# Two-layer trunk with recurrent and convolution mixers and product-key expert layers

A Trainium2 kernel in Tile, and a series of changes to it. Each change is traced through the code, then its result is given.

The kernel pushes one list of `Item` objects through `run_stream`, which at step n traces `prep` of a later item, `split` of the next, `post` of the previous one, and `pre` and `pe` of item n. The weights of `dense_item`, `z_item` and `v_item` arrive by `nc.sync.dma_start` into tiles of tag "raw"; a `z_item` first transposes its tile on VectorE into tag "ut", and `split_w` makes a rounded `hi` on ScalarE and a remainder `lo` on VectorE or GpSimd. `mm3` multiplies the two parts against the activations in `rnd8` on TensorE. Each ring of loads is primed once, up to six steps before its first item, and a further load is traced when an item of that ring has been read. Slot reuse within each tag and the order in which the code puts work on the engine queues decide what waits for what.

## The inputs

The reference program's inputs, by name, type and shape:

~~~text
x_prompt: float32 [1, 256, 1024]
x_sample: float32 [1, 32, 1024]
c_prompt: float32 [1, 1024]
c_sample: float32 [1, 1024]
state_lru_h: float32 [1, 1, 1024]
state_lru_conv: float32 [1, 1, 3, 1024]
state_dwconv: float32 [1, 1, 30, 1024]
ada_w: float32 [2, 1024, 6144]
ada_b: float32 [2, 6144]
norm_mix: float32 [2, 1024]
norm_ffn: float32 [2, 1024]
norm_final: float32 [1024]
lru_w_in: float32 [1, 1024, 2048]
lru_b_in: float32 [1, 2048]
lru_conv_w: float32 [1, 4, 1024]
lru_conv_b: float32 [1, 1024]
lru_gate_a_w: float32 [1, 8, 128, 128]
lru_gate_a_b: float32 [1, 1024]
lru_gate_x_w: float32 [1, 8, 128, 128]
lru_gate_x_b: float32 [1, 1024]
lru_lambda: float32 [1, 1024]
lru_w_out: float32 [1, 1024, 1024]
lru_b_out: float32 [1, 1024]
cf_w_pw1: float32 [1, 1024, 2048]
cf_b_pw1: float32 [1, 2048]
cf_dw_w: float32 [1, 31, 1024]
cf_dw_b: float32 [1, 1024]
cf_ln_g: float32 [1, 1024]
cf_ln_b: float32 [1, 1024]
cf_w_pw2: float32 [1, 1024, 1024]
cf_b_pw2: float32 [1, 1024]
peer_w_q: float32 [2, 1024, 2048]
peer_k1: float32 [2, 128, 128]
peer_k2: float32 [2, 128, 128]
peer_u: float32 [2, 16384, 1024]
peer_v: float32 [2, 16384, 1024]
~~~

## The kernel

This version passes the check below. Parts that the changes do not touch are left out, as marked.

~~~python
import math
from contextlib import ExitStack
import concourse.bass as bass
import concourse.tile as tile
from concourse import mybir
from concourse.masks import make_identity
from concourse._compat import with_exitstack
F32 = mybir.dt.float32
F32R = mybir.dt.float32r
I32 = mybir.dt.int32
U32 = mybir.dt.uint32
AF = mybir.ActivationFunctionType
ALU = mybir.AluOpType
AX = mybir.AxisListType
PSUM = bass.MemoryType.PSUM
DRAM = bass.MemoryType.DRAM
P = 128
D = 1024
C = 8
NP = 256
NS = 32
T = NP + NS
NE = 16384
NKEY = 128
HEADS = 8
TOPK = 16
ET = NE // P
EPS = 1e-6
LRU_C = 8.0
CW = 31
NEG = -3.0e38
RUN = [TOPK // (i + 1) for i in range(TOPK)]
OFF = [sum(RUN[:i]) for i in range(TOPK)]
NCAND = sum(RUN)
BIG = ET * NP
NB = 2
@with_exitstack
def trunk_kernel(ctx: ExitStack, tc: tile.TileContext, I: dict, O: list):
    nc = tc.nc
    ctx.enter_context(tc.manual_schedule())
    V, S, G, TE = nc.vector, nc.scalar, nc.gpsimd, nc.tensor
    const = ctx.enter_context(tc.tile_pool(name="const", bufs=1))
    bigp = ctx.enter_context(tc.tile_pool(name="bigp", bufs=1))
    strm = ctx.enter_context(tc.tile_pool(name="strm", bufs=2))
    work = ctx.enter_context(tc.tile_pool(name="work", bufs=2))
    psA = ctx.enter_context(tc.tile_pool(name="psA", bufs=4, space=PSUM))
    psB = ctx.enter_context(tc.tile_pool(name="psB", bufs=4, space=PSUM))
    drp = ctx.enter_context(tc.tile_pool(name="drp", bufs=1, space=DRAM))
    big = bigp.tile([P, BIG], F32, name="big")
    rnd = [bigp.tile([P, C * T], F32R, name=f"rnd{i}") for i in range(2)]
    NSCR = 3840
    scr = bigp.tile([P, NSCR], F32, name="scr")
    xsave = drp.tile([P, C * T], F32, name="xsave")
    hsave = drp.tile([P, D], F32, name="hsave")
    def bview(off, n):
        return big[:, off:off + n]
    def bank(acc=False):
        if acc:
            return psA.tile([P, 512], F32, tag="acc", name="acc")
        return psB.tile([P, 512], F32, tag="b", name="b")
    ident = const.tile([P, P], F32, name="ident")
    make_identity(nc, ident)
    ones = const.tile([P, P], F32, name="ones")
    V.memset(ones, 1.0 / D)
    eps = const.tile([P, 1], F32, name="eps")
    dummy = const.tile([P, 1], F32, name="dummy")
    V.memset(eps, EPS)
    one1 = const.tile([P, 1], F32, name="one1")
    V.memset(one1, 1.0)
    iota = const.tile([P, P], F32, name="iota")
    G.iota(iota, [[1, P]], base=0, channel_multiplier=0, allow_small_or_imprecise_dtypes=True)
    offs = const.tile([P, TOPK], F32, name="offs")
    for i in range(TOPK):
        G.memset(offs[:, i:i + 1], float(OFF[i]))
    dmask = const.tile([P, 32], F32, name="dmask")
# ... lines 76 to 83 left out
    def flat(name):
        ap = I[name]
        return ap.rearrange(" ".join("abcdef"[:len(ap.shape)]) + " -> (" + " ".join("abcdef"[:len(ap.shape)]) + ")")
    def fvec(name, lo=0, n=None, key=None):
        ap = flat(name)
        n = ap.shape[0] if n is None else n
        vec(key or name, ap[lo:lo + n].rearrange("(r p) -> r p", p=P), n // P)
    fvec("c_prompt")
    fvec("c_sample")
# ... lines 93 to 100 left out
    vecT = const.tile([P, nvt * P], F32, name="vecT")
    vec_rows = {}
    def load_vec(b, eng):
# ... lines 104 to 107 left out
        for name, ap, rows in vec_items:
            lo, hi = max(r0, b * P), min(r0 + rows, (b + 1) * P)
            if lo < hi:
                eng.dma_start(rt[lo - b * P:hi - b * P], ap[lo - r0:hi - r0])
            r0 += rows
    def finish_vec(b):
        pt = bank()
        TE.transpose(pt[:, :P], vec_rows[b], ident)
        V.tensor_copy(vecT[:, b * P:(b + 1) * P], pt[:, :P])
    def vc(name, j=0, n=1):
        return vecT[:, vcol[name] + j:vcol[name] + j + n]
    GRP = ((0, 0, NP), (1, NP, T))
    def v8(off, w=T):
        return bview(off, C * w).rearrange("p (c t) -> p c t", c=C)
    class Item:
        def __init__(self, load, pe, prep=None, split=None, post=None, pre=None, tpe=2.9, use=(0, 0, 0),
                     ring=("raw", 3)):
            self.load, self.pe, self.prep, self.split, self.post, self.pre = load, pe, prep, split, post, pre
            self.tpe, self.use = tpe, use
            self.ring = ring
            self.extra = []
            self.post_first = False
    class Thread:
        def __init__(self, ops, group=None):
            self.ops, self.pos, self.last, self.step, self.group = ops, 0, None, -1, group
    items = []
    threads = []
    budget = {"V": 0.0, "S": 0.0, "G": 0.0}
    CAP = {"V": 2.6, "S": 2.6, "G": 2.0}
    rate = {"next": 0}
    def run_threads(n):
        started = {}
        for th in list(threads):
            if th.group is not None:
                k = started.get(th.group[0], 0)
                if k >= th.group[1]:
                    continue
                started[th.group[0]] = k + 1
            while th.pos < len(th.ops):
                op = th.ops[th.pos]
                eng, cost, fn = op[:3]
                if eng == "R":
                    if n < rate["next"]:
                        break
                    rate["next"] = max(rate["next"], n) + cost
                    th.pos += 1
                    continue
                if eng == "C":
                    if not fn():
                        break
                    th.pos += 1
                    continue
                hop = op[3] if len(op) > 3 else (0 if eng == th.last or th.last is None else 1)
                if n < th.step + hop:
                    break
                if eng in budget:
                    if budget[eng] < min(cost, CAP[eng]):
                        break
                    budget[eng] -= cost
                else:
                    for e in budget:
                        budget[e] += cost
                fn()
                th.last, th.step = eng, n
                th.pos += 1
            if th.pos == len(th.ops):
                threads.remove(th)
                if th.group is not None:
                    started[th.group[0]] -= 1
    def drain_threads():
        while threads:
            for e in budget:
                budget[e] = 1e9
            run_threads(drain_threads.n)
            drain_threads.n += 8
        for e in budget:
            budget[e] = 0.0
        rate["next"] = 0
    drain_threads.n = 1 << 30
    def run_stream():
        N = len(items)
        rings, first = {}, {}
        for k, main in enumerate(items):
            for it in [main] + main.extra:
                rings.setdefault(it.ring, []).append(it)
                first.setdefault(it.ring, k)
        def load_next(ring):
            if rings[ring]:
                rings[ring].pop(0).load()
        def stage(k, what):
            if not 0 <= k < N:
                return
            it = items[k]
            f = getattr(it, what)
            if f is not None:
                f()
            last = "prep" if it.prep is not None else "split" if it.split is not None else "pe"
            if what == last:
                load_next(it.ring)
            for e in it.extra:
                f = getattr(e, what)
                if f is not None:
                    f()
                if what == "pe":
                    load_next(e.ring)
        for n in range(-4, N + 1):
            for r, k in first.items():
                if n == max(k - 6, -4):
                    for _ in range(r[1]):
                        load_next(r)
            early = 0 <= n - 1 < N and items[n - 1].post_first
            if early:
                stage(n - 1, "post")
            stage(n + 2, "prep")
            stage(n + 1, "split")
            if not early:
                stage(n - 1, "post")
            stage(n, "pre")
            if not 0 <= n < N:
                continue
            stage(n, "pe")
            it = items[n]
            for e, u in zip("VSG", it.use):
                budget[e] = min(CAP[e], budget[e] + it.tpe + sum(x.tpe for x in it.extra) - u)
            run_threads(n)
    def split_w(src, pool_lo=False):
        hi = strm.tile([P, 1024], F32R, tag="hi", name="hi", bufs=3)
        lo = strm.tile([P, 1024], F32R, tag="lo", name="lo", bufs=2)
        S.copy(hi, src)
        (G if pool_lo else V).tensor_tensor(lo, src, hi.bitcast(F32), op=ALU.subtract)
        return hi, lo
    def mm3(ps, w, a, n):
        k = 0
        for wi, ais in ((0, (0, 1)), (1, (0,))):
            for c in range(C):
                for ai in ais:
                    TE.matmul(ps, w[wi][:, c * P:(c + 1) * P], a[ai][:, c, :n], start=(k == 0), stop=(k == 3 * C - 1))
                    k += 1
    rnd8 = [r.rearrange("p (c t) -> p c t", c=C) for r in rnd]
    def raw_tile():
        return strm.tile([P, 1024], F32, tag="raw", name="raw", bufs=3)
    def dense_item(w_ap, fc, post, pre=None, perm=False, pool=False):
        st = {}
        col = w_ap[:, fc * P:(fc + 1) * P]
        def load():
            st["raw"] = raw_tile()
            r3 = st["raw"].rearrange("p (c f) -> p c f", c=C)
            if perm:
                for q in range(4):
                    nc.sync.dma_start(r3[32 * q:32 * q + 32],
                                      col[q * 256:(q + 1) * 256].rearrange("(b d) f -> d b f", d=32))
            else:
                nc.sync.dma_start(r3, col.rearrange("(c p) f -> p c f", p=P))
        def split():
            st["w"] = split_w(st["raw"], pool)
        def pe():
            st["ps"] = bank()
            mm3(st["ps"][:, :T], st["w"], rnd8, T)
        return Item(load, pe, split=split, post=lambda: post(st["ps"]), pre=pre, tpe=3.2,
                    use=(0, 1.3, 2.4) if pool else (1.2, 1.3, 0))
    scT = const.tile([P, C, 32], F32, name="scT")
    V.memset(scT, 0.0)
    adaT = [const.tile([P, 2, 48], F32, name=f"adaT{l}") for l in range(2)]
    ring_pos = {}
    def ada_unit(l, u, ring, pre=None, now=False):
        st = {}
        out = []
        for k in range(C):
            pos = ring_pos[ring[0]] = ring_pos.get(ring[0], -1) + 1
            def load(k=k, pos=pos):
                st[k] = bview(ring[1] + pos % ring[2] * 1024, 1024)
                nc.sync.dma_start(st[k], I["ada_w"][l, k * P:(k + 1) * P, u * D:(u + 1) * D])
            def pe(k=k):
                if k == 0:
                    st["ps"] = bank(True)
                for j in range(2):
                    g = k % 2 * 2 + j
                    TE.matmul(st["ps"][32 * g:32 * g + 32, :], scT[:, k, :], st[k][:, j * 512:(j + 1) * 512],
                              start=(k < 2), stop=(k >= C - 2))
            out.append(Item(load, pe, tpe=0.5, ring=(ring[0], ring[2]), pre=pre if k == 0 else None))
        def tr(m):
            def f():
                TE.transpose(st["ps"][:, m * P:(m + 1) * P], st["row", m % 2], ident)
            return f
        def cp(m):
            def f():
                row = st["row", m % 2] = work.tile([P, P], F32, tag="vrow", name="arow")
                S.copy(row, st["ps"][:, m * P:(m + 1) * P])
            return f
        def fin():
            src = st["ps"].rearrange("p (m r h w) -> p r h m w", m=4, r=2, h=2)
            b = vc("ada_b", l * 48 + u * 8, 8).rearrange("p (h m) -> p h m", h=2)
            for g in range(2):
                dst = adaT[l][:, g, u * 8:(u + 1) * 8].rearrange("p (h m) -> p h m", h=2)
                V.tensor_tensor(dst, src[:, 0, :, :, g], b, op=ALU.add)
                V.tensor_tensor(dst, src[:, 1, :, :, g], dst, op=ALU.add)
        def post():
            if now:
                for m in range(4):
                    cp(m)()
                    tr(m)()
                fin()
            else:
                threads.append(Thread([("S", 0.2, cp(0)), ("S", 0.2, cp(1)), ("P", 0.15, tr(0)), ("P", 0.15, tr(1)),
                                       ("S", 0.2, cp(2)), ("S", 0.2, cp(3)), ("P", 0.15, tr(2)), ("P", 0.15, tr(3)),
                                       ("V", 0.4, fin)]))
        out[-1].post = post
        return out
    def ada(l, g, which, c):
        return adaT[l][:, g, which * 8 + c:which * 8 + c + 1]
    def ada8(l, g, which):
        return adaT[l][:, g, which * 8:which * 8 + 8]
# ... lines 320 to 322 left out
    def sqrt_ahead():
        S.activation(dummy, eps, AF.Sqrt)
# ... lines 325 to 334 left out
    modA = const.tile([P, 2, C], F32, name="modA")
    def mod_scale(l, gname, sc):
        for g, lo, hi in GRP:
            V.scalar_tensor_tensor(modA[:, g], ada8(l, g, sc), 1.0, vc(gname, l * C, C), op0=ALU.add, op1=ALU.mult)
    def sample_mod(l, x8, r, out8, sh, lo=NP):
        bc = [P, C, NS]
        o = out8[:, :, lo:lo + NS]
        G.tensor_tensor(o, x8[:, :, NP:T], r.unsqueeze(1).to_broadcast(bc), op=ALU.mult)
        G.tensor_tensor(o, o, modA[:, 1].unsqueeze(2).to_broadcast(bc), op=ALU.mult)
        G.tensor_tensor(o, o, ada8(l, 1, sh).unsqueeze(2).to_broadcast(bc), op=ALU.add)
    def split_hi(src8, c, lo=0, hi=T):
        S.copy(rnd8[0][:, c, lo:hi], src8[:, c, lo:hi])
    def split_lo(src8, c, lo=0, hi=T):
        V.tensor_tensor(rnd8[1][:, c, lo:hi], src8[:, c, lo:hi], rnd8[0][:, c, lo:hi].bitcast(F32), op=ALU.subtract)
    def staggered(*stages):
        for k in range(C + max(d for d, _ in stages)):
            for d, f in stages:
                if 0 <= k - d < C:
                    f(k - d)
    def norm0(h8):
# ... lines 355 to 358 left out
        def sample(c):
            S.activation(h8[:, c, NP:T], h8[:, c, NP:T], AF.Identity, bias=ada(0, 1, 0, c), scale=modA[:, 1, c:c + 1])
        staggered((0, prompt), (0, sample), (1, lambda c: split_hi(h8, c)), (2, lambda c: split_lo(h8, c)))
    def to_blocks(fn, dst8, src8, c, lo, hi):
        q, bh = c // 2, c % 2
        for b4 in range(4):
            i0 = slice(32 * b4, 32 * b4 + 32)
            fn(dst8[32 * q:32 * q + 32, 4 * bh + b4, lo:hi], src8[i0, c, lo:hi], b4, i0)
    shp = const.tile([P, 2, C], F32, name="shp")
# ... lines 368 to 398 left out
    def rows_out(cols, n, dst_list):
        pt = bank()
        TE.transpose(pt[:n, :P], cols, ident)
        ot = work.tile([P, P], F32, tag="vrow", name="orow")
# ... lines 403 to 406 left out
    eidx = work.tile([P, NS], U32, name="eidx", bufs=1)
    gsel = work.tile([P, NS], F32, name="gsel", bufs=1)
    zs = work.tile([P, NS], F32, name="zs", bufs=1)
    smx = work.tile([P, 2 * HEADS + 2], F32, name="smx", bufs=1)
    gz = big.rearrange("p (i t) -> p i t", t=NP)
    HK = HEADS * TOPK
    def peer_items(l, st, x8, sq8, hT8, hp8, rep8, ada_list):
        U, VV = I["peer_u"], I["peer_v"]
# ... lines 415 to 417 left out
        def keys():
            kr = [scr[:, 3072 + i * P:3072 + (i + 1) * P] for i in range(2)]
            pt = {}
            def load():
                for i, n in enumerate(("peer_k1", "peer_k2")):
                    nc.sync.dma_start(kr[i], I[n][l])
# ... lines 424 to 430 left out
        def begin():
# ... lines 432 to 434 left out
            def hi(b):
                S.activation(rnd8[0][:, b, :NP], hp8[:, b, :NP], AF.Identity, bias=shp[:, 0, b:b + 1])
            def lo(b):
                V.scalar_tensor_tensor(rnd8[1][:, b, :NP], hp8[:, b, :NP], shp[:, 0, b:b + 1],
                                       rnd8[0][:, b, :NP].bitcast(F32), op0=ALU.add, op1=ALU.subtract)
# ... lines 440 to 452 left out
                def f():
                    pt = st["hp", half] = bank()
                    for c in range(4):
                        TE.transpose(pt[:, c * P:(c + 1) * P], rep8[0][:, half * 4 + c].rearrange("p a t -> p (a t)"),
                                     ident)
                return f
            def ev(half):
                def f():
                    S.copy(hs[:, half * 512:(half + 1) * 512], st["hp", half])
                    if half == 1:
                        nc.sync.dma_start(hsave, hs)
# ... lines 464 to 469 left out
        NH = 2 * HEADS + 2
        NA = NH * TOPK
# ... lines 472 to 486 left out
        def wq_post(h, half):
            def post(ps):
                k = 2 * h + half
                q = scr[:, 1152 + half * T:1152 + (half + 1) * T]
                sc = scr[:, 1728 + half * 256:1728 + half * 256 + 256].rearrange("p (a k) -> p a k", a=2)
                S.copy(q, ps[:, :T])
                def scores():
                    pt = st["sc", k] = bank()
                    for tt in range(2):
                        TE.matmul(pt[:, tt * P:(tt + 1) * P], q[:, tt * P:(tt + 1) * P], kT[:, half],
                                  start=True, stop=True)
                    if k == 0:
                        st["ss"] = bank(True)
                    j = h // 2
                    o = (half * 2 + h % 2) * P
                    TE.matmul(st["ss"][32 * j:32 * j + 32, o:o + P], q[:, NP:T], kT[:, half], start=True, stop=True)
                def ev():
                    S.copy(sc.rearrange("p a k -> p (a k)"), st.pop(("sc", k))[:, :2 * P])
                def top():
                    top16(*[(vals[half][:, tt * HEADS + h], idxs[half][:, tt * HEADS + h], sc[:, tt])
                            for tt in range(2)])
                ops = [("P", 0.7, scores), ("S", 0.35, ev), ("V", 1.4, top)]
                if k == 15:
                    ops += [("S", 0.5, lambda: S.copy(ssc.rearrange("p i h k -> p (i h k)"), st.pop("ss")))]
                    for i in range(2):
                        ops.append(("V", 1.4, lambda i=i: top16(
                            *[(vals[i][:, 2 * HEADS + hl], idxs[i][:, 2 * HEADS + hl], ssc[:, i, hl])
                              for hl in range(2)])))
                    ops.append(("V", 0, start_select))
                threads.append(Thread(ops))
# ... lines 517 to 562 left out
                def f():
                    for r, lim in lims:
                        for a in hh:
                            V.scalar_tensor_tensor(tmp[:, a], pos[:, a], float(lim),
                                                   dl[:, a, r:r + 1].to_broadcast(bc), op0=ALU.is_ge, op1=ALU.mult)
                        for a in hh:
                            V.tensor_tensor(dst[:, a], dst[:, a], tmp[:, a], op=ALU.add)
# ... lines 570 to 602 left out
                def f():
                    pt = st["slot", tt] = bank()
                    for n, a in enumerate((i1, i2, sv)):
                        TE.transpose(pt[:, n * P:(n + 1) * P],
                                     a[:, tt * HEADS:(tt + 1) * HEADS].rearrange("p h k -> p (h k)"), ident)
                return f
            def ev(tt):
                def f():
                    pt = st.pop(("slot", tt))
                    S.copy(slotT[:, :, tt * P:(tt + 1) * P], pt[:, :3 * P].rearrange("p (n t) -> p n t", n=3))
# ... lines 613 to 622 left out
        def start_select():
            threads.append(Thread(select_ops()))
# ... lines 625 to 671 left out
        def z_item(i):
            s = {}
            def load():
                s["raw"] = raw_tile()
                r3 = s["raw"].rearrange("p (e d) -> p e d", e=4)
                rows = U[l, i * P:(i + 1) * P]
                for q in range(4):
                    nc.sync.dma_start(r3[32 * q:32 * q + 32],
                                      rows[:, q * 256:(q + 1) * 256].rearrange("(eb ee) d -> ee eb d", eb=4))
            def prep():
                s["ut"] = strm.tile([P, 1024], F32, tag="ut", name="ut", bufs=2)
                V.transpose(s["ut"].rearrange("p (b e n) -> p e b n", b=8, e=4),
                            s["raw"].rearrange("p (e b n) -> p e b n", e=4, b=8))
            def split():
                pool_lo = lo_on_pool(i)
                it.use = (1.5, 1.3, 2.4) if pool_lo else (2.6, 1.3, 0)
                s["w"] = split_w(s["ut"], pool_lo)
            def pe():
                if i % 2 == 0:
                    st["zb"] = bank()
                mm3(st["zb"][:, (i % 2) * NP:(i % 2 + 1) * NP], s["w"], rnd8, NP)
            def post():
                ps = st["zb"].rearrange("p (i t) -> p i t", i=2)
                nt = st["nt"]
                dst = gz[:, i - 1:i + 1, :]
                if nt < NP:
                    S.activation(dst[:, :, nt:], ps[:, :, nt:], AF.Gelu_apprx_tanh)
                if nt:
                    S.activation(ps[:, :, :nt], ps[:, :, :nt], AF.Gelu_apprx_tanh)
                    V.tensor_tensor(dst[:, :, :nt], ps[:, :, :nt], dst[:, :, :nt], op=ALU.mult)
                st["nz"] = i + 1
            it = Item(load, pe, prep=prep, split=split, post=post if i % 2 else None, tpe=2.9)
            return it
        hs_v = scr[:, 2 * D:3 * D]
        lz = scr[:, 2 * D:3 * D].rearrange("p (s t) -> p s t", s=NS)
# ... lines 707 to 737 left out
                    g = 2 * (s % 2) + half
                    TE.matmul(st["sps"][32 * g:32 * g + 32, :], lz[:, s], gt[:, half * 512:(half + 1) * 512],
                              start=(s < 2), stop=(s >= NS - 2))
            ops = [("R", 1.6, None), ("G", 0.1, ga), ("P", 0.9, mm, 3)]
            if s == NS - 1:
                ops += fin["sample"]
            return ops
        acc = [[None, None], [None, None]]
        wsp = {}
        def v_item(i):
            s = {}
            def load():
                s["raw"] = raw_tile()
                nc.sync.dma_start(s["raw"], VV[l, i * P:(i + 1) * P])
            def split():
                if i == 0:
                    assert st["nt"] == NP
                if i % 2 == 0 and i:
                    split_gz()
                s["w"] = split_w(s["raw"])
            def split_gz():
                o = (i // 2 % 4) * 2 * NP
                w = wsp[i // 2] = [r[:, o:o + 2 * NP] for r in rnd]
                src = gz[:, i:i + 2, :].rearrange("p i t -> p (i t)")
                S.copy(w[0], src)
                V.tensor_tensor(w[1], src, w[0].bitcast(F32), op=ALU.subtract)
            def pe():
                if i == 0:
                    for tt in range(2):
                        for half in range(2):
                            acc[tt][half] = bank(True)
                w = wsp[i // 2]
                order = [(b, aa, tt) for b, aa in ((0, (0, 1)), (1, (0,))) for tt in range(2)]
                if i == ET - 1:
                    order.sort(key=lambda o: o[2])
                for b, aa, tt in order:
                    if True:
                        c0 = (i % 2) * NP + tt * P
                        for a in aa:
                            for half in range(2):
                                TE.matmul(acc[tt][half], w[a][:, c0:c0 + P], s["w"][b][:, half * 512:(half + 1) * 512],
                                          start=(i == 0 and a == 0 and b == 0), stop=(i == ET - 1 and b == 1))
            return Item(load, pe, split=split, pre=split_gz if i == 0 else None, tpe=2.72, use=(1.5, 1.3, 0))
        out = []
        ada_list = list(ada_list)
        for i in range(ET):
            z = z_item(i)
            if i == 0:
                z.pre = begin
            out.append(z)
            if 1 <= i <= HEADS:
                for half in range(2):
                    out.append(dense_item(I["peer_w_q"][l], 2 * i - 2 + half, wq_post(i - 1, half), perm=True,
                                          pool=True))
            elif i:
                z.extra = ada_list[:1 + i % 2]
                del ada_list[:1 + i % 2]
        assert not ada_list
        for i in range(ET):
            out.append(v_item(i))
        return out, acc, fin
    def sample_out(l, st, x8, tm, done):
        s = {}
        sq, r = scr[:, 0:C * NS].rearrange("p (c t) -> p c t", c=C), scr[:, C * NS:(C + 1) * NS]
        def ev():
            S.copy(tm, st["sps"])
        def tr():
            s["pt"] = bank()
            for c in range(4):
                TE.transpose(s["pt"][:, c * P:(c + 1) * P], tm[:, c * P:(c + 1) * P], ident)
        def up():
            red = scr[:, 3328:3328 + 256].rearrange("p (c h t) -> p c h t", c=4, h=2)
            src = s["pt"].rearrange("p (c b h t) -> p c b h t", c=4, b=2, h=2)
            V.tensor_copy(red, src[:, :, 0])
            V.tensor_tensor(red, red, src[:, :, 1], op=ALU.add)
            for k in range(C):
                V.scalar_tensor_tensor(x8[:, k, NP:T], red[:, k % 4, k // 4], ada(l, 1, 5, k), x8[:, k, NP:T],
                                       op0=ALU.mult, op1=ALU.add)
        def mm():
            s["ps"] = bank()
            for c in range(C):
                TE.matmul(s["ps"][:, :NS], ones, sq[:, c, :], start=(c == 0), stop=(c == C - 1))
        return [("S", 0.5, ev), ("P", 0.6, tr), ("V", 1.5, up),
                ("S", 0.4, lambda: S.activation(sq, x8[:, :, NP:T], AF.Square)), ("P", 0.6, mm),
                ("S", 0.3, lambda: S.activation(r, s["ps"][:, :NS], AF.Sqrt, bias=eps)),
                ("V", 0.3, lambda: V.reciprocal(r, r)), ("X", 0, lambda: done(r), 0)]
    tst = const.tile([P, 8], F32, name="tst")
    def rows_of(col8, dst, o=512):
        s = {}
        def diag(h):
            def f():
                s["d"] = scr[:, o:o + 512]
                for c in range(4):
                    V.tensor_scalar(s["d"][:, c * P:(c + 1) * P], ident, col8[:, 4 * h + c:4 * h + c + 1], None,
                                    op0=ALU.mult)
            return f
        def mm(h):
            def f():
                s["ps"] = bank()
                TE.matmul(s["ps"], ones, s["d"], start=True, stop=True)
            return f
        def ev(h):
# ... lines 840 to 844 left out
            def f():
                s["ps"] = bank()
                for c in range(4):
                    TE.transpose(s["ps"][:, c * P:(c + 1) * P], x8[:, 4 * h + c, tt * P:(tt + 1) * P], ident)
# ... lines 849 to 852 left out
    HALF = [(tt, slice(h * 512, (h + 1) * 512)) for tt in range(2) for h in range(2)]
    def prompt_out(acc, xt, tm, g2):
# ... lines 855 to 865 left out
        return rs
    def with_ada(its, units):
        for k, it in enumerate(its):
            n = 2 if 3 <= k < 10 else 1
            it.extra = units[:n]
            del units[:n]
        for it in its[2 * C:]:
            it.post_first = True
        assert not units
    XT0 = BIG - C * T
    SQ = XT0 - C * T
    HT = SQ - C * T
    HP = HT - C * T
    REP = HP - 2 * D
# ... lines 880 to 885 left out
    GATE = v8(o); o += C * T
    XW = 3 + NP + 3 + NS
    XP = v8(o, XW); o += C * XW
    XC = v8(o); o += C * T
    RA = v8(o); o += C * T
    IB = v8(o); o += C * T
    ML = v8(o); o += C * T
    GW = bview(o, 2 * D).rearrange("p (n h j) -> p n h j", n=2, h=HEADS); o += 2 * D
    assert o <= REP - 1024
    TMP = sq8
    PO, SO = 3, 3 + NP + 3
    sp = const.tile([P, 6, C], F32, name="sp")
# ... lines 898 to 945 left out
    def rec_post(c):
        def post(ps):
            S.activation(XP[:, c, PO:PO + NP], ps[:, :NP], AF.Identity, bias=vc("lru_b_in", C + c))
            S.activation(XP[:, c, SO:SO + NS], ps[:, NP:T], AF.Identity, bias=vc("lru_b_in", C + c))
            def conv():
                for lo, hi, o0 in ((0, NP, PO), (NP, T, SO)):
                    n = hi - lo
                    V.tensor_scalar(XC[:, c, lo:hi], XP[:, c, o0 - 3:o0 - 3 + n], vc("lru_conv_w", c),
                                    vc("lru_conv_b", c), op0=ALU.mult, op1=ALU.add)
                    for k in range(1, 4):
                        V.scalar_tensor_tensor(XC[:, c, lo:hi], XP[:, c, o0 - 3 + k:o0 - 3 + k + n],
                                               vc("lru_conv_w", k * C + c), XC[:, c, lo:hi], op0=ALU.mult, op1=ALU.add)
            s = {}
            def gates():
                for n in range(2):
                    s[n] = bank()
                    TE.matmul(s[n][:, :T], GW[:, n, c], XC[:, c, :], start=True, stop=True)
            def sig():
                for n, dst, b in ((0, RA, "lru_gate_a_b"), (1, IB, "lru_gate_x_b")):
                    S.activation(dst[:, c, :], s[n][:, :T], AF.Sigmoid, bias=vc(b, c))
                S.activation(ML[:, c, :], RA[:, c, :], AF.Tanh, scale=sp[:, 4, c:c + 1])
            def ib():
                G.tensor_tensor(IB[:, c, :], IB[:, c, :], XC[:, c, :], op=ALU.mult)
                if c == C - 1:
                    lru_tail()
            threads.append(Thread([("V", 1.8, conv), ("P", 1.0, gates), ("S", 1.2, sig), ("G", 0.9, ib)]))
        return post
    def lru_tail():
        n = {"v1": 0, "sq": 0, "v2": 0}
# ... lines 975 to 995 left out
    def gate_post(c):
        def post(ps):
            S.activation(GATE[:, c, :], ps[:, :T], AF.Identity, bias=vc("lru_b_in", c))
        return post
    def pre_wout():
        drain_threads()
# ... lines 1002 to 1020 left out
    def pre_ada0():
        start0()
    stp0, stp1 = {}, {}
    ra, rb, rc = ("ada0", 11056, 6), ("ada1", 0, 4), ("ada2", 60 * NP, 6)
    a00 = ada_unit(0, 0, ra, pre=pre_ada0, now=True) + ada_unit(0, 1, ra, now=True)
    a00[6].pre = x_T
    a00[12].pre = lru_consts
    items += a00
    a01 = [it for u in (2, 4, 3) for it in ada_unit(0, u, rb)]
    d = []
    for c in range(C):
        d.append(dense_item(w_in, C + c, rec_post(c),
                            pre=(lambda: norm0(hT8)) if c == 0 else None))
    for c in range(C):
        d.append(dense_item(w_in, c, gate_post(c)))
    for c in range(C):
        d.append(dense_item(w_out, c, (lambda c: lambda ps: residual(0, x8, sq8, hp8, ps, c, 2, "lru_b_out", stp0))(c),
                            pre=pre_wout if c == 0 else None))
    d[2 * C + 1].pre = state0
    with_ada(d, a01)
    items += d
    a1 = ada_unit(0, 5, rc) + [it for u in range(2) for it in ada_unit(1, u, rc)]
    it0, acc0, fin0 = peer_items(0, stp0, x8, sq8, hT8, hp8, rep8, a1)
    pre_b = it0[0].pre
    def pre_peer0():
        drain_threads()
        pre_b()
    it0[0].pre = pre_peer0
    BY_V, BY_SHIFT = (0, 1, 2, 7), (3, 4, 5, 6)
    o = 0
    DWW = bview(o, 4 * 1024).rearrange("p (c q j m) -> p c q j m", c=4, q=4, j=8); o += 4096
    SW = 30 + NP + 30 + NS
    GLU = v8(o, SW); o += C * SW
    x8b = v8(o); o += C * T
    tms = bview(o, 512); o += 512
    TMB = bview(o, 2 * D).rearrange("p (a d) -> p a d", a=2)
    RTS = bview(o, 5 * P)
    SH = bview(o, 16 * SW).rearrange("p (c q t) -> p c q t", c=4, q=4); o += 16 * SW
    XTO = o
    XTB = bview(o, 2 * D).rearrange("p (a d) -> p a d", a=2); o += 2 * D
# ... lines 1061 to 1065 left out
    DPO, DSO = 30, 30 + NP + 30
    OW = SW - 30
    wv = scr[:, 3072:3072 + 2 * P].rearrange("p (b r) -> p b r", b=2)
    TAPS = scr[:, 3584:3584 + 4 * CW]
    CA = [scr[:, 640 + i * 320:640 + i * 320 + OW] for i in range(2)]
    CG, CT = scr[:, 3072:3072 + OW], [bview(XTO + i * 320, OW) for i in range(9)]
    CM, CD, CV = (scr[:, 1536 + (i + 1) * T:1536 + (i + 2) * T] for i in range(3))
    dw = I["cf_dw_w"][0]
    def tap(c, k):
        i = k * 3 + c if c < 3 else 3 * CW + k
        return TAPS[:, i:i + 1]
    def conv_loads():
        V.memset(RTS[:, :2 * P], 0.0)
        for b in range(2):
            for sh in range(4):
                n = 8 if sh < 3 else 7
                nc.sync.dma_start(RTS[:16 * n, b * P + 32 * sh:b * P + 32 * sh + 32],
                                  dw[sh::4, b * 512:(b + 1) * 512].rearrange("j (r m) -> j r m", m=32))
# ... lines 1084 to 1112 left out
    def x_back(x8):
        nc.sync.dma_start(x8, xsave.rearrange("p (c t) -> p c t", c=C))
    vs = len(it0) - ET
    def chain(f, g):
        def h():
# ... lines 1118 to 1120 left out
        return h
    def at_v(its, i, fn):
        it = its[len(its) - ET + i]
        it.pre = chain(it.pre, fn)
    def side0(r):
        mod_scale(1, "norm_mix", 1)
# ... lines 1127 to 1169 left out
    def gt_post(c):
        def post(ps):
            S.activation(scr[:, (c % 2) * T:(c % 2 + 1) * T], ps[:, :T], AF.Sigmoid, bias=vc("cf_b_pw1", C + c))
        return post
    def val_post(c):
        def post(ps):
            sg = scr[:, (c % 2) * T:(c % 2 + 1) * T]
            V.scalar_tensor_tensor(GLU[:, c, DPO:DPO + NP], ps[:, :NP], vc("cf_b_pw1", c), sg[:, :NP],
                                   op0=ALU.add, op1=ALU.mult)
            V.scalar_tensor_tensor(GLU[:, c, DSO:DSO + NS], ps[:, NP:T], vc("cf_b_pw1", c), sg[:, NP:T],
                                   op0=ALU.add, op1=ALU.mult)
            if c in BY_V:
                conv_vector(c)
            elif c % 2 == 0:
                conv_shift(c - 1)
        return post
    def conv_vector(c):
# ... lines 1187 to 1189 left out
            def f():
                for k in range(k0, k1):
                    dst, src = CA[k % 2], GLU[:, c, k:k + OW]
                    if k == 0:
                        V.tensor_scalar(dst, src, tap(c, k), vc("cf_dw_b", c), op0=ALU.mult, op1=ALU.add)
                    elif k == 1:
                        V.tensor_scalar(dst, src, tap(c, k), None, op0=ALU.mult)
                    else:
                        V.scalar_tensor_tensor(dst, src, tap(c, k), dst, op0=ALU.mult, op1=ALU.add)
                if k1 == own:
                    if last:
                        V.tensor_tensor(CA[0], CA[0], CG, op=ALU.add)
                        assert st1["others"] == CW
                    for lo, hi, o0 in ((0, NP, 0), (NP, T, DSO - 30)):
                        V.tensor_tensor(D8[:, c, lo:hi], CA[0][:, o0:o0 + hi - lo], CA[1][:, o0:o0 + hi - lo],
                                        op=ALU.add)
            return f
        def other(k):
            def f():
                dst = CG if k == own else CT[k - own - 1]
                S.activation(dst, GLU[:, c, k:k + OW], AF.Copy, scale=tap(c, k))
                if k > own:
                    G.tensor_tensor(CG, CG, dst, op=ALU.add)
                st1["others"] = k + 1
            return f
        if last:
            sqrt_ahead()
            threads.append(Thread([("S", 0.45, other(k), 0 if (k - own) % 3 else 1) for k in range(own, CW)]))
        ops = [("V", 2.6, some(k, min(k + 6, own)), 1) for k in range(0, own, 6)]
        ops.append(("X", 0, lambda: centred(c), 0))
# ... lines 1220 to 1223 left out
    def conv_shift(c0):
# ... lines 1225 to 1227 left out
            def f():
                for q in range(4):
                    nc.sync.dma_start(SH[32 * s_:32 * s_ + 32, i0:i0 + 2, q, 0:SW - s_],
                                      GLU[32 * q:32 * q + 32, c0:c0 + 2, s_:SW])
            return f
        def conv(i):
            def f():
                s["ps"] = bank()
                for j in range(8):
                    for q in range(4):
                        TE.matmul(s["ps"][32 * q:32 * q + 32, :OW], DWW[:, i0 + i, q, j],
                                  SH[:, i0 + i, q, 4 * j:4 * j + OW], start=(j == 0), stop=(j == 7))
            return f
        ops = [("D", 0, shift(0), 1), ("D", 0, shift(1), 1), ("D", 0, shift(2), 1), ("D", 0, shift(3), 1)]
        for i in range(2):
            ops += [("P", 4.5, conv(i), 4 if i == 0 else 1),
                    ("S", 0.5, lambda i=i: (conv_ev(c0 + i, s["ps"]), centred(c0 + i)))]
        threads.append(Thread(ops))
    done = []
    def centred(c):
        done.append(c)
        if len(done) <= 4:
            n = len(done)
            def mean():
                if n == 1:
                    st1["m4"] = bank(True)
                TE.matmul(st1["m4"][:, :T], ones, D8[:, c, :], start=(n == 1), stop=(n == 4))
            ops = [("P", 0.3, mean)]
            if n == 4:
                ops.append(("S", 0.4, lambda: S.activation(CM, st1["m4"][:, :T], AF.Copy, scale=2.0)))
                ops.append(("X", 0, lambda: [moments(k) for k in done[:4]], 0))
                st1["m"] = True
            threads.append(Thread(ops))
        else:
            moments(c)
    def moments(c):
# ... lines 1264 to 1267 left out
        def mm():
            n = st1["n"] = st1.get("n", 0) + 1
            if n == 1:
                st1["s1"], st1["s2"] = bank(True), bank(True)
            TE.matmul(st1["s1"][:, :T], ones, D8[:, c, :], start=(n == 1), stop=(n == C))
            TE.matmul(st1["s2"][:, :T], ones, sq8[:, c, :], start=(n == 1), stop=(n == C))
        threads.append(Thread([("V", 0.4, sub), ("S", 0.4, sq), ("P", 0.5, mm)]))
    def pre_pw2():
# ... lines 1276 to 1288 left out
        staggered((0, lambda c: V.tensor_tensor(D8[:, c, :], D8[:, c, :], r, op=ALU.mult)),
                  (1, lambda c: S.activation(hT8[:, c, :], D8[:, c, :], AF.Silu, bias=vc("cf_ln_b", c),
                                             scale=vc("cf_ln_g", c))),
                  (2, lambda c: split_hi(hT8, c)), (3, lambda c: split_lo(hT8, c)))
    a2 = [it for u in (2, 4, 3) for it in ada_unit(1, u, rd)]
    d = []
    for n, c in enumerate((0, 1, 3, 4, 2, 5, 6, 7)):
        d.append(dense_item(I["cf_w_pw1"][0], C + c, gt_post(c), pre=pre_pw1 if n == 0 else None, pool=True))
        d.append(dense_item(I["cf_w_pw1"][0], c, val_post(c), pool=True))
    for c in range(C):
        d.append(dense_item(I["cf_w_pw2"][0], c,
                            (lambda c: lambda ps: residual(1, x8b, sq8, hp8, ps, c, 2, "cf_b_pw2", stp1))(c),
                            pre=pre_pw2 if c == 0 else None))
    with_ada(d, a2)
    items += d
    def state1():
        for o0, dst in ((DPO + NP - 30, dw_p), (DSO + NS - 30, dw_s)):
            for b in range(2):
                so = scr[:, 3400:3520]
                V.tensor_copy(so.rearrange("p (k c) -> p c k", c=C), GLU[:, :, o0 + 15 * b:o0 + 15 * b + 15])
                rows_out(so, 120, [(0, 120, dst[0, 0, 15 * b:15 * b + 15].rearrange("k (c p) -> (k c) p", p=P))])
    it1, acc1, fin1 = peer_items(1, stp1, x8b, sq8, hT8, hp8, rep8, ada_unit(1, 5, ("ada4", 60 * NP, 6)))
    pre_c = it1[0].pre
    def pre_peer1():
        drain_threads()
        pre_c()
    it1[0].pre = pre_peer1
    o = 0
    x8c = v8(o); o += C * T
    XTC = bview(o, 2 * D).rearrange("p (a d) -> p a d", a=2); o += 2 * D
    TMC = bview(o, 2 * D).rearrange("p (a d) -> p a d", a=2); o += 2 * D
    G2C = bview(o, D); o += D
    NFR = bview(o, D); o += D
# ... lines 1322 to 1352 left out
_INS = ['x_prompt', 'x_sample', 'c_prompt', 'c_sample', 'state_lru_h', 'state_lru_conv', 'state_dwconv', 'ada_w', 'ada_b',
# ... lines 1354 to 1357 left out
_OUTS = [((1, NP, D), 'float32'), ((1, NS, D), 'float32'), ((1, 1, D), 'float32'), ((1, 1, 3, D), 'float32'),
         ((1, 1, 30, D), 'float32'), ((1, 1, D), 'float32'), ((1, 1, 3, D), 'float32'), ((1, 1, 30, D), 'float32')]
def kernel(**inputs):
# ... lines 1361 to 1364 left out
    from concourse.bass_utils import run_bass_kernel_spmd as _run
    nc = _bacc.Bacc("TRN2", target_bir_lowering=False, num_devices=1)
    arrays, args, outs = {}, {}, []
    for name in _INS:
        a = _np.ascontiguousarray(inputs[name])
        arrays[f"in_{name}_dram"] = a
        args[name] = nc.dram_tensor(f"in_{name}_dram", a.shape, _mybir.dt.from_np(a.dtype), kind="ExternalInput").ap()
    for i, (shape, dtype) in enumerate(_OUTS):
        dt = _mybir.dt.from_np(_np.dtype(dtype))
        outs.append(nc.dram_tensor(f"out_{i}_dram", shape, dt, kind="ExternalOutput").ap())
# ... lines 1375 to 1379 left out
~~~

## The check

Each version is built for the chip and then run in the instruction-level simulator with its race detector on. The run must end, and the outputs must be finite and agree with the reference within bounds. A version can fail by a data race (a PSUM bank conflict among them), a semaphore race, a deadlock, NaN or inf, wrong values, a read of memory that it has not written, or a refusal by the build. The simulator fills memory that was never written with NaN and refuses most reads of bytes that still belong to an earlier tile. Tile gives a tile its slot at its first write; tiles of one tag take their slots in the order in which the code first writes them, while other ready work may be reordered; a deadlock over slots is found when the kernel is built.

## Change 1, to the kernel above

~~~diff
--- before.py
+++ after.py
@@ -121,7 +121,7 @@
         return bview(off, C * w).rearrange("p (c t) -> p c t", c=C)
     class Item:
         def __init__(self, load, pe, prep=None, split=None, post=None, pre=None, tpe=2.9, use=(0, 0, 0),
-                     ring=("raw", 3)):
+                     ring=("raw", 2)):
             self.load, self.pe, self.prep, self.split, self.post, self.pre = load, pe, prep, split, post, pre
             self.tpe, self.use = tpe, use
             self.ring = ring
~~~

The change lowers the default ring depth of `Item` from three loads in flight to two, while `raw_tile` keeps its three buffers. Two things are to be checked: whether `run_stream` issues each item's `load` before its `prep` or `split` reads the raw tile, and whether mixed `z_item` and `dense_item` stages, which consume out of item order, keep the "raw" first writes in an order the slots can serve.

`load_next` pops `rings[ring]` in item order. Priming at step `max(k - 6, -4)` traces two loads and each read traces one more, so ahead of a read that follows q others, loads 0 to q+1 stand in the code. Within a step `stage(n + 2, "prep")` comes before `stage(n + 1, "split")`, so a `z_item` overtakes only the one dense item in front of it. The "raw" order z0, z1, d0, d1, z2 is read as z0, z1, d0, z2, d1. The overtaking z2 is load 4 with q = 3, and load 4 is traced: the count is exact.

`raw_tile` keeps `bufs=3`. Load j is traced after j-1 reads and follows j tiles, of which only j-2 must be given back. Those reads are the `V.transpose` of `prep`, or the `S.copy` and subtraction of `split_w`, and all stand before the load. Any freed slot serves, so the order of z2 and d1 does not matter. No load waits for work behind it.

Verdict: it passes the check.

Result: the version passed the check.

## Change 2, on top of change 1

~~~diff
--- before.py
+++ after.py
@@ -126,6 +126,7 @@
             self.tpe, self.use = tpe, use
             self.ring = ring
             self.extra = []
+            self.free = False
             self.post_first = False
     class Thread:
         def __init__(self, ops, group=None):
@@ -191,9 +192,16 @@
             for it in [main] + main.extra:
                 rings.setdefault(it.ring, []).append(it)
                 first.setdefault(it.ring, k)
+        held = {r: [] for r in rings}
         def load_next(ring):
             if rings[ring]:
-                rings[ring].pop(0).load()
+                held[ring].append(rings[ring].pop(0))
+                held[ring][-1].load()
+        def free(it):
+            it.free = True
+            while held[it.ring] and held[it.ring][0].free:
+                held[it.ring].pop(0)
+                load_next(it.ring)
         def stage(k, what):
             if not 0 <= k < N:
                 return
@@ -203,23 +211,23 @@
                 f()
             last = "prep" if it.prep is not None else "split" if it.split is not None else "pe"
             if what == last:
-                load_next(it.ring)
+                free(it)
             for e in it.extra:
                 f = getattr(e, what)
                 if f is not None:
                     f()
                 if what == "pe":
-                    load_next(e.ring)
-        for n in range(-4, N + 1):
+                    free(e)
+        for n in range(-5, N + 1):
             for r, k in first.items():
-                if n == max(k - 6, -4):
+                if n == max(k - 6, -5):
                     for _ in range(r[1]):
                         load_next(r)
             early = 0 <= n - 1 < N and items[n - 1].post_first
             if early:
                 stage(n - 1, "post")
-            stage(n + 2, "prep")
-            stage(n + 1, "split")
+            stage(n + 3, "prep")
+            stage(n + 2, "split")
             if not early:
                 stage(n - 1, "post")
             stage(n, "pre")
@@ -232,7 +240,7 @@
             run_threads(n)
     def split_w(src, pool_lo=False):
         hi = strm.tile([P, 1024], F32R, tag="hi", name="hi", bufs=3)
-        lo = strm.tile([P, 1024], F32R, tag="lo", name="lo", bufs=2)
+        lo = strm.tile([P, 1024], F32R, tag="lo", name="lo", bufs=3)
         S.copy(hi, src)
         (G if pool_lo else V).tensor_tensor(lo, src, hi.bitcast(F32), op=ALU.subtract)
         return hi, lo
@@ -244,13 +252,16 @@
                     TE.matmul(ps, w[wi][:, c * P:(c + 1) * P], a[ai][:, c, :n], start=(k == 0), stop=(k == 3 * C - 1))
                     k += 1
     rnd8 = [r.rearrange("p (c t) -> p c t", c=C) for r in rnd]
-    def raw_tile():
-        return strm.tile([P, 1024], F32, tag="raw", name="raw", bufs=3)
+    def raw_tile(it=None):
+        return strm.tile([P, 1024], F32, tag=it.ring[0] if it else "raw", name="raw", bufs=2)
+    def alternate(its, part):
+        for it in its[1::2]:
+            it.ring = ("ut", 2, part)
     def dense_item(w_ap, fc, post, pre=None, perm=False, pool=False):
         st = {}
         col = w_ap[:, fc * P:(fc + 1) * P]
         def load():
-            st["raw"] = raw_tile()
+            st["raw"] = raw_tile(st["it"])
             r3 = st["raw"].rearrange("p (c f) -> p c f", c=C)
             if perm:
                 for q in range(4):
@@ -263,8 +274,9 @@
         def pe():
             st["ps"] = bank()
             mm3(st["ps"][:, :T], st["w"], rnd8, T)
-        return Item(load, pe, split=split, post=lambda: post(st["ps"]), pre=pre, tpe=3.2,
-                    use=(0, 1.3, 2.4) if pool else (1.2, 1.3, 0))
+        it = st["it"] = Item(load, pe, split=split, post=lambda: post(st["ps"]), pre=pre, tpe=3.2,
+                             use=(0, 1.3, 2.4) if pool else (1.2, 1.3, 0))
+        return it
     scT = const.tile([P, C, 32], F32, name="scT")
     V.memset(scT, 0.0)
     adaT = [const.tile([P, 2, 48], F32, name=f"adaT{l}") for l in range(2)]
@@ -747,7 +759,7 @@
         def v_item(i):
             s = {}
             def load():
-                s["raw"] = raw_tile()
+                s["raw"] = raw_tile(s["it"])
                 nc.sync.dma_start(s["raw"], VV[l, i * P:(i + 1) * P])
             def split():
                 if i == 0:
@@ -777,7 +789,8 @@
                             for half in range(2):
                                 TE.matmul(acc[tt][half], w[a][:, c0:c0 + P], s["w"][b][:, half * 512:(half + 1) * 512],
                                           start=(i == 0 and a == 0 and b == 0), stop=(i == ET - 1 and b == 1))
-            return Item(load, pe, split=split, pre=split_gz if i == 0 else None, tpe=2.72, use=(1.5, 1.3, 0))
+            it = s["it"] = Item(load, pe, split=split, pre=split_gz if i == 0 else None, tpe=2.72, use=(1.5, 1.3, 0))
+            return it
         out = []
         ada_list = list(ada_list)
         for i in range(ET):
@@ -793,8 +806,9 @@
                 z.extra = ada_list[:1 + i % 2]
                 del ada_list[:1 + i % 2]
         assert not ada_list
-        for i in range(ET):
-            out.append(v_item(i))
+        vs = [v_item(i) for i in range(ET)]
+        alternate(vs[8:], (l, 1))
+        out += vs
         return out, acc, fin
     def sample_out(l, st, x8, tm, done):
         s = {}
@@ -1038,6 +1052,7 @@
                             pre=pre_wout if c == 0 else None))
     d[2 * C + 1].pre = state0
     with_ada(d, a01)
+    alternate(d[:16], (0, 0))
     items += d
     a1 = ada_unit(0, 5, rc) + [it for u in range(2) for it in ada_unit(1, u, rc)]
     it0, acc0, fin0 = peer_items(0, stp0, x8, sq8, hT8, hp8, rep8, a1)
@@ -1300,6 +1315,7 @@
                             (lambda c: lambda ps: residual(1, x8b, sq8, hp8, ps, c, 2, "cf_b_pw2", stp1))(c),
                             pre=pre_pw2 if c == 0 else None))
     with_ada(d, a2)
+    alternate(d[:16], (1, 0))
     items += d
     def state1():
         for o0, dst in ((DPO + NP - 30, dw_p), (DSO + NS - 30, dw_s)):
~~~

The change runs `prep` and `split` one step earlier, gives `lo` three buffers, releases ring entries in order through `free`, and puts alternate dense and `v_item` loads into tag "ut". Two things are to be checked: whether `free` issues every `load` before its tile is read, and whether "ut" loads and the `z_item` transposes sharing those two slots never wait on each other in a cycle.

`free` pops only while `held[it.ring][0].free`, so load p of a depth-two ring is traced once its items 0 to p-2 have been read. `prep` of item k runs at step k-3 and `split` at k-2, `prep` first within a step, so a `z_item` overtakes one dense item only. In z0, z1, d0, d1, z2 the last is position 4, and positions 0 to 2 are read by then, so its load exists. A "raw" load needs only slots whose readers already stand in the code.

The transpose of item k needs the "ut" slot of item k-2 or of an earlier one, whose `split` ran by step k-4. The alternated `d[:16]` end with eight more dense items between them and z0, so their tiles are split before their layer's transposes. If v9 is item w, its ring is primed at w-6, while z127, item w-10, was split at w-12. The `part` key stops each ring at its group's end. If layer 1's dense items follow v127 directly, their "ut" ring is primed four steps before v127, while v125 and v127 hold both slots. The loads of v125 to v127 are traced already, so the loads of d1 and d3 wait for splits that need neither of them. `hi` and `lo` hold items n, n+1 and n+2 in three slots, the oldest freed by `pe` of n-1.

Verdict: it passes the check.

Result: the version passed the check.

## Change 3, on top of change 1

~~~diff
--- before.py
+++ after.py
@@ -210,9 +210,9 @@
                     f()
                 if what == "pe":
                     load_next(e.ring)
-        for n in range(-4, N + 1):
+        for n in range(-5, N + 1):
             for r, k in first.items():
-                if n == max(k - 6, -4):
+                if n == max(k - 6, -5):
                     for _ in range(r[1]):
                         load_next(r)
             early = 0 <= n - 1 < N and items[n - 1].post_first
@@ -244,8 +244,11 @@
                     TE.matmul(ps, w[wi][:, c * P:(c + 1) * P], a[ai][:, c, :n], start=(k == 0), stop=(k == 3 * C - 1))
                     k += 1
     rnd8 = [r.rearrange("p (c t) -> p c t", c=C) for r in rnd]
-    def raw_tile():
-        return strm.tile([P, 1024], F32, tag="raw", name="raw", bufs=3)
+    def raw_tile(it=None):
+        return strm.tile([P, 1024], F32, tag=it.ring[0] if it else "raw", name="raw", bufs=2)
+    def alternate(its):
+        for it in its[1::2]:
+            it.ring = ("ut", 2)
     def dense_item(w_ap, fc, post, pre=None, perm=False, pool=False):
         st = {}
         col = w_ap[:, fc * P:(fc + 1) * P]
@@ -793,8 +796,9 @@
                 z.extra = ada_list[:1 + i % 2]
                 del ada_list[:1 + i % 2]
         assert not ada_list
-        for i in range(ET):
-            out.append(v_item(i))
+        vs = [v_item(i) for i in range(ET)]
+        alternate(vs[8:])
+        out += vs
         return out, acc, fin
     def sample_out(l, st, x8, tm, done):
         s = {}
~~~

The change starts the stream one step earlier, gives "raw" two buffers, and moves alternate later `v_item` entries to ring `("ut", 2)`, their loads still calling `raw_tile()`. Two things are to be checked: whether the two rings' loads together can always obtain the two "raw" slots, and whether layer-1 `v_item` loads from the shared ring hold no slot that earlier items need.

The `load` of `v_item` still calls `raw_tile()`, so its tile has tag "raw" with `bufs=2` whichever ring traced it. Let v0 be item b. `alternate(vs[8:])` starts with v9, item b+9, so ring `("ut", 2)` is primed at the head of step b+3. v3 was split at step b+2, and the other ring's v4 and v5 hold both slots. Priming traces the loads of v9 and v11; only then does the split of v4 trace the load of v6.

First writes of one tag keep code order. v9 takes the slot that v4's split frees, v11 the one from v5, and v6 finds none of two. v9's slot is freed by its `split_w` at step b+8. That `split_w` writes a `hi` tile, which comes after the `hi` of v6 from step b+5, and that `S.copy` reads v6's unloaded tile. v6 waits for v9 or v11, and both wait for v6.

The shared ring holds a second fault: layer 0's v125 would trace layer 1's v9 into "raw". It lies later in the stream.

Verdict: it deadlocks.

Result: the version deadlocked.

~~~text
DeadlockException: Deadlock detected!
Tile raw_8729 (needed by I-8730, InstDMACopy from kernel.py::754) is waiting for a slot of tag 'raw' (without tag= or offset=, a tile's tag is its name) of pool 'strm' (bufs=2); all of that tag's slots are held by raw_8719, raw_8721.
If the tiles on a line above must be live at the same time, raise bufs= for their tag or give some of them another tag.
  line 1379, in kernel: with _tile.TileContext(nc) as tc:
~~~

## Change 4, on top of change 2

~~~diff
--- before.py
+++ after.py
@@ -254,9 +254,9 @@
     rnd8 = [r.rearrange("p (c t) -> p c t", c=C) for r in rnd]
     def raw_tile(it=None):
         return strm.tile([P, 1024], F32, tag=it.ring[0] if it else "raw", name="raw", bufs=2)
-    def alternate(its, part):
+    def alternate(its):
         for it in its[1::2]:
-            it.ring = ("ut", 2, part)
+            it.ring = ("ut", 2)
     def dense_item(w_ap, fc, post, pre=None, perm=False, pool=False):
         st = {}
         col = w_ap[:, fc * P:(fc + 1) * P]
@@ -807,7 +807,7 @@
                 del ada_list[:1 + i % 2]
         assert not ada_list
         vs = [v_item(i) for i in range(ET)]
-        alternate(vs[8:], (l, 1))
+        alternate(vs[8:])
         out += vs
         return out, acc, fin
     def sample_out(l, st, x8, tm, done):
@@ -1052,7 +1052,7 @@
                             pre=pre_wout if c == 0 else None))
     d[2 * C + 1].pre = state0
     with_ada(d, a01)
-    alternate(d[:16], (0, 0))
+    alternate(d[:16])
     items += d
     a1 = ada_unit(0, 5, rc) + [it for u in range(2) for it in ada_unit(1, u, rc)]
     it0, acc0, fin0 = peer_items(0, stp0, x8, sq8, hT8, hp8, rep8, a1)
@@ -1315,7 +1315,7 @@
                             (lambda c: lambda ps: residual(1, x8b, sq8, hp8, ps, c, 2, "cf_b_pw2", stp1))(c),
                             pre=pre_pw2 if c == 0 else None))
     with_ada(d, a2)
-    alternate(d[:16], (1, 0))
+    alternate(d[:16])
     items += d
     def state1():
         for o0, dst in ((DPO + NP - 30, dw_p), (DSO + NS - 30, dw_s)):
~~~

The change drops the `part` key from `alternate`, so all alternated dense and `v_item` entries of both layers form one ring `("ut", 2)`. Two things are to be checked: whether loads that `free` issues past the end of one group leave "ut" slots for the `z_item` transposes in between, and whether the single priming in `run_stream` still issues each later group's loads before their `split`.

All alternated items now stand in one list: d1, d3 to d15 of layer 0, then v9, v11 and onward. `free` keeps two loads ahead, so the split of d13 traces the load of v9 and the split of d15 that of v11. Both use tag "ut", which has two slots. The eight `w_out` items and then z0 follow.

z0's `V.transpose` needs a "ut" slot, and v9 and v11 hold both. A slot returns after `split_w` of v9, whose `hi` is first written after z0's `hi`, and z0's `S.copy` reads the very "ut" tile that cannot be written. The circle is closed. In the same step the last `w_out` item's subtraction stands behind that transpose on VectorE, whose queue the Trainium skill's PSUM page calls strict FIFO. Its raw tile and z0's therefore keep both "raw" slots, and z1's load waits too.

The single priming does not make a load late, since each `free` traces the next entry two ahead of its `split`. The loads come too early.

Verdict: it deadlocks.

Result: the version deadlocked.

~~~text
DeadlockException: Deadlock detected!
Tile raw_1492 (needed by I-1493, InstDMACopy from kernel.py::691) is waiting for a slot of tag 'raw' (without tag= or offset=, a tile's tag is its name) of pool 'strm' (bufs=2); all of that tag's slots are held by raw_1390, raw_1438.
Tile ut_1486 (needed by I-1487, InstStreamTranspose from kernel.py::695) is waiting for a slot of tag 'ut' (without tag= or offset=, a tile's tag is its name) of pool 'strm' (bufs=2); all of that tag's slots are held by raw_1063, raw_974.
If the tiles on a line above must be live at the same time, raise bufs= for their tag or give some of them another tag.
  line 1391, in kernel: with _tile.TileContext(nc) as tc:
~~~

## Change 5, on top of change 2

~~~diff
--- before.py
+++ after.py
@@ -211,16 +211,16 @@
                 f()
             last = "prep" if it.prep is not None else "split" if it.split is not None else "pe"
             if what == last:
-                free(it)
+                load_next(it.ring)
             for e in it.extra:
                 f = getattr(e, what)
                 if f is not None:
                     f()
                 if what == "pe":
-                    free(e)
-        for n in range(-5, N + 1):
+                    load_next(e.ring)
+        for n in range(-4, N + 1):
             for r, k in first.items():
-                if n == max(k - 6, -5):
+                if n == max(k - 6, -4):
                     for _ in range(r[1]):
                         load_next(r)
             early = 0 <= n - 1 < N and items[n - 1].post_first
@@ -1052,7 +1052,6 @@
                             pre=pre_wout if c == 0 else None))
     d[2 * C + 1].pre = state0
     with_ada(d, a01)
-    alternate(d[:16], (0, 0))
     items += d
     a1 = ada_unit(0, 5, rc) + [it for u in range(2) for it in ada_unit(1, u, rc)]
     it0, acc0, fin0 = peer_items(0, stp0, x8, sq8, hT8, hp8, rep8, a1)
@@ -1315,7 +1314,6 @@
                             (lambda c: lambda ps: residual(1, x8b, sq8, hp8, ps, c, 2, "cf_b_pw2", stp1))(c),
                             pre=pre_pw2 if c == 0 else None))
     with_ada(d, a2)
-    alternate(d[:16], (1, 0))
     items += d
     def state1():
         for o0, dst in ((DPO + NP - 30, dw_p), (DSO + NS - 30, dw_s)):
~~~

The change replaces `free` by direct `load_next` calls, starts the stream at -4 again, and stops alternating the dense items. Two things are to be checked: whether two "raw" slots suffice where a `z_item` `prep` calls `load_next` before the preceding dense item's `split`, and whether every `load`, including those primed at the later start, precedes the `prep` or `split` that reads its tile.

Each read now traces one load through `load_next`, so load j follows j-1 reads. Two "raw" slots demand j-1 releases from the j earlier tiles, exactly the reads already in the code. Where z2 overtakes d1, the slots hold d1 and z2. The `prep` of z2 puts its `V.transpose` ahead of d2's load, and d2 takes z2's slot from the free pool while d1 stays unread. The `split` of d1 then traces d3's load, which takes d1's slot. Neither waits for later work.

Before a read with q others ahead, loads 0 to q+1 are traced; z2 is load 4 with q = 3. The bound -4 alters only rings whose first item is below 2, such as "ada0", read first by `pe` at step 0. The "raw" ring begins after the sixteen items of `a00`, primed at k-6 and split at k-2. With v9 as item w, its loads are primed at w-6, and z127, item w-10, was split at w-12, so the "ut" slots come from earlier splits.

Verdict: it passes the check.

Result: the version passed the check.

## Change 6, on top of change 2

~~~diff
--- before.py
+++ after.py
@@ -226,8 +226,8 @@
             early = 0 <= n - 1 < N and items[n - 1].post_first
             if early:
                 stage(n - 1, "post")
-            stage(n + 3, "prep")
-            stage(n + 2, "split")
+            stage(n + 2, "prep")
+            stage(n + 1, "split")
             if not early:
                 stage(n - 1, "post")
             stage(n, "pre")
~~~

The change returns `prep` and `split` to two and one steps ahead, keeping the `free` release, the alternate rings and the earlier stream start. Two things are to be checked: whether the last `z_item` transposes and splits release tag "ut" without depending on the `v_item` loads primed into it, and whether `free` still issues each `load` before the `prep` or `split` that reads it.

Let v9 be item w, so z127 is item w-10. Its transpose now runs at step w-12 and its `split` at w-11, while ring `("ut", 2, (l, 1))` is primed at w-6. The loads of v9 and v11 take the two slots that z126 and z127 give back, and both `split_w` calls stand five or more steps earlier in the code. Among the `z_item` entries, the transpose of item k at step k-2 needs the slot of item k-2 or of an earlier one, split by step k-3. The alternated `d[:16]` are all split before z0, with eight dense items in between. No transpose waits for a `v_item` load that stands behind it in the code. If layer 1's dense items follow v127 directly, their "ut" ring is primed four steps before v127, while v125 and v127 hold both slots. The loads of v125 to v127 are traced already, so the loads of d1 and d3 wait for splits that need neither of them.

`free` traces load p of a depth-two ring once positions 0 to p-2 are read. `prep` reads at k-2, `split` at k-1, and `prep` goes first in a step, so a `z_item` passes one dense item at most. For z2 at position 4, positions 0 to 2 are read, and its load is there. Priming the "raw" and "ut" rings at k-6 precedes their first read at k-1. `lo` needs two of its three slots.

Verdict: it passes the check.

Result: the version passed the check.

## Change 7, to the kernel above

~~~diff
--- before.py
+++ after.py
@@ -218,8 +218,8 @@
             early = 0 <= n - 1 < N and items[n - 1].post_first
             if early:
                 stage(n - 1, "post")
-            stage(n + 2, "prep")
-            stage(n + 1, "split")
+            stage(n + 3, "prep")
+            stage(n + 2, "split")
             if not early:
                 stage(n - 1, "post")
             stage(n, "pre")
~~~

The change runs `prep` three items ahead and `split` two items ahead, with all buffer counts unchanged. Two things are to be checked: whether each `lo` write waiting for one of two slots waits only on matmuls that need nothing queued behind that write, and whether `st["nt"]` already equals `NP` when the first `v_item` reaches its earlier `split`.

`split_w` writes `lo` with `bufs=2`. Let d0, the first `w_in` item, be item m. Its `split` runs at step m-2, that of d1 at m-1, and that of d2 at step m, before `stage(n, "pre")` and `stage(n, "pe")` of d0. When d2's `lo` is to be written, d0 and d1 hold both slots, and d0's is freed only by its matmuls in `pe`.

Those matmuls read `rnd8`, and d0's `pre` is `norm0(hT8)`, which ends in `staggered(...)` with `split_lo(h8, c)`. `split_lo` writes `rnd8[1]` by `V.tensor_tensor`, traced after d2's subtraction on VectorE. The kernel enters `tc.manual_schedule()`, and the Trainium skill's PSUM page calls that queue strict FIFO. So d2's `lo` waits for d0's matmuls, they wait for `rnd8[1]`, and its write waits behind d2's `lo`. The raw tile of d2 stays held for that subtraction beside d3 and d4, so the load of d5 finds none of three slots.

`assert st["nt"] == NP` compares a Python value during tracing. It holds no slot and orders no instruction, so it leaves this circle as it is.

Verdict: it deadlocks.

Result: the version deadlocked.

~~~text
DeadlockException: Deadlock detected!
Tile lo_356 (needed by I-358, InstTensorTensor from kernel.py::237) is waiting for a slot of tag 'lo' (without tag= or offset=, a tile's tag is its name) of pool 'strm' (bufs=2); all of that tag's slots are held by lo_340, lo_348.
Tile raw_359 (needed by I-360, InstDMACopy from kernel.py::260) is waiting for a slot of tag 'raw' (without tag= or offset=, a tile's tag is its name) of pool 'strm' (bufs=3); all of that tag's slots are held by raw_287, raw_343, raw_351.
If the tiles on a line above must be live at the same time, raise bufs= for their tag or give some of them another tag.
  line 1375, in kernel: with _tile.TileContext(nc) as tc:
~~~
